# A change to a kernel

A Trainium2 kernel in raw Bass. Each change is traced through the code before it is run; then its result is given, and at the end why.

## The inputs

From the reference program:

~~~python
D_MODEL = 1024
BATCH = 1
SEQ = 1024
DEPTH = 1
DEC_BATCH = 8
DEC_SEQ = 4
PAST_LEN = 1024
PAGE_SIZE = 128
HEAD_DIM = 64
MIX_W = D_MODEL
ATT_W = MIX_W // 2
SB_HEADS = ATT_W // HEAD_DIM
SB_BIAS_INIT = -7.0
CONV_CH = MIX_W - ATT_W
CONV_WIDTH = 31
IN_W = 3 * ATT_W + 2 * CONV_CH
Q_BLOCK = 128
N_EXPERTS = 16
N_EXPERT_GROUPS = 4
EXPERTS_PER_GROUP = N_EXPERTS // N_EXPERT_GROUPS
TOP_K = 2
D_EXPERT = D_MODEL // 2
EPS = 1e-6
kernel_name = 'hymba_stickbreak_conformer_moe_step'
_drawn_inputs = setup_inputs
def setup_inputs(seed: int = 0) -> dict:
    key = jax.random.key(seed)
    ks = jax.random.split(key, 32)
    f32 = jnp.float32
    n_pages = PAST_LEN // PAGE_SIZE
    n_used = DEC_BATCH * n_pages
    n_pool = n_used + n_used // 4
    nrm = lambda k, shape, s: jax.random.normal(k, shape, f32) * s
    page_table = jax.random.permutation(ks[5], n_pool)[:n_used].reshape(DEC_BATCH, n_pages).astype(jnp.int32)
    return {
        'x_prompt': nrm(ks[0], (BATCH, SEQ, D_MODEL), 1.0),
        'x_sample': nrm(ks[1], (DEC_BATCH, DEC_SEQ, D_MODEL), 1.0),
        'cache_k': nrm(ks[2], (DEPTH, n_pool, PAGE_SIZE, SB_HEADS, HEAD_DIM), 1.0),
        'cache_v': nrm(ks[3], (DEPTH, n_pool, PAGE_SIZE, SB_HEADS, HEAD_DIM), 1.0),
        'state_conv': nrm(ks[4], (DEPTH, DEC_BATCH, CONV_WIDTH - 1, CONV_CH), 0.5),
        'page_table': page_table,
        'c_prompt': nrm(ks[6], (BATCH, D_MODEL), 1.0),
        'c_sample': nrm(ks[7], (DEC_BATCH, D_MODEL), 1.0),
        'w_ada': nrm(ks[8], (DEPTH, D_MODEL, 6 * D_MODEL), 0.5 * D_MODEL ** -0.5),
        'b_ada': nrm(ks[9], (DEPTH, 6 * D_MODEL), 0.02),
        'norm_mix': 1.0 + nrm(ks[10], (DEPTH, D_MODEL), 0.05),
        'norm_ffn': 1.0 + nrm(ks[11], (DEPTH, D_MODEL), 0.05),
        'w_in': nrm(ks[12], (DEPTH, D_MODEL, IN_W), D_MODEL ** -0.5),
        'q_norm': 1.0 + nrm(ks[13], (DEPTH, HEAD_DIM), 0.05),
        'k_norm': 1.0 + nrm(ks[14], (DEPTH, HEAD_DIM), 0.05),
        'sb_bias': SB_BIAS_INIT + nrm(ks[25], (DEPTH, SB_HEADS), 0.1),
        'conv_w': nrm(ks[15], (DEPTH, CONV_WIDTH, CONV_CH), CONV_WIDTH ** -0.5),
        'conv_b': nrm(ks[16], (DEPTH, CONV_CH), 0.02),
        'conv_ln_g': 1.0 + nrm(ks[17], (DEPTH, CONV_CH), 0.05),
        'conv_ln_b': nrm(ks[18], (DEPTH, CONV_CH), 0.02),
        'w_out': nrm(ks[19], (DEPTH, MIX_W, D_MODEL), MIX_W ** -0.5),
        'w_router': nrm(ks[20], (D_MODEL, N_EXPERTS), D_MODEL ** -0.5),
        'b_router': nrm(ks[21], (N_EXPERTS,), 0.01),
        'w_gate': nrm(ks[22], (DEPTH, N_EXPERTS, D_MODEL, D_EXPERT), D_MODEL ** -0.5),
        'w_up': nrm(ks[23], (DEPTH, N_EXPERTS, D_MODEL, D_EXPERT), D_MODEL ** -0.5),
        'w_down': nrm(ks[24], (DEPTH, N_EXPERTS, D_EXPERT, D_MODEL), D_EXPERT ** -0.5),
    }
def setup_inputs(seed=0):
    import zlib
    import numpy as np
    out = dict(_drawn_inputs(seed))
    spreads = {}
    factors = {'cache_k': 7.533,
     'cache_v': 5.912,
     'q_norm': 8.0,
     'sb_bias': 6.979,
     'conv_b': 5.156,
     'conv_ln_g': 4.128,
     'conv_ln_b': 8.0}
    for name, (base, spread) in spreads.items():
        noise = np.random.default_rng([zlib.crc32(name.encode()), seed]).standard_normal(out[name].shape)
        drawn = base * np.exp(spread * noise) if base else spread * noise
        out[name] = jnp.asarray(drawn.astype(out[name].dtype))
    for name, factor in factors.items():
        out[name] = (out[name] * factor).astype(out[name].dtype)
    return out
~~~

## The kernel

This version passes the check below. Parts that the changes do not touch are left out, as marked.

~~~python
from contextlib import ExitStack
import concourse.bass as bass
from concourse import mybir
F32 = mybir.dt.float32
BF16 = mybir.dt.bfloat16
I32 = mybir.dt.int32
ALU = mybir.AluOpType
ACT = mybir.ActivationFunctionType
AX_X = mybir.AxisListType.X
P = 128
EPS = 1e-6
NEG = -1.0e30
# ... lines 13 to 25 left out
def decoder_step(nc, x_prompt, x_sample, cache_k, cache_v, state_conv, page_table, c_prompt, c_sample,
# ... lines 27 to 30 left out
    SEQ, D = x_prompt.shape[1:]
    DB, DS = x_sample.shape[:2]
# ... lines 33 to 39 left out
    E, _, F = w_gate.shape[1:]
    EG = 4
    EPG = E // EG
    KD = D // P
    NTP = SEQ // P
# ... lines 45 to 48 left out
    NCHUNK = w_in.shape[2] // 512
    NADA = w_ada.shape[2] // D
    UR = P // 2
    MU = (2 * TOK + E * (UR - 1)) // UR
    UNITS_GROUP = (2 * TOK + E // EG * (UR - 1)) // UR
    MP = UNITS_GROUP + UNITS_GROUP % 2
    MT = MP + 4
    MB = MU // 2
    NC = MT + MB
    assert MB <= MP and UR <= NC and TOK // UR + 1 <= NC
    KF = F // P
    assert AW == 512 and CC == 512 and D == 1024 and PAGE == P and NS == 32 and F == 512
    NLATE = NADA - 2
    AC = D // 4
    mods_d = nc.dram_tensor("mods_d", [NLATE - 1, NS, D], F32).ap()
    qT_d = nc.dram_tensor("qT_d", [NPAIR, P, SEQ], F32).ap()
    kT_d = nc.dram_tensor("kT_d", [NPAIR, P, SEQ], F32).ap()
    h2_d = nc.dram_tensor("h2_d", [TOK, D], F32).ap()
    g2_d = nc.dram_tensor("g2_d", [NS, D], F32).ap()
    xp, xs = x_prompt[0], x_sample.rearrange("a b d -> (a b) d")
    yp, ys = y_prompt[0], y_sample.rearrange("a b d -> (a b) d")
    kp_out = new_k_prompt[0, 0].rearrange("n h d -> n (h d)")
    vp_out = new_v_prompt[0, 0].rearrange("n h d -> n (h d)")
    ks_out = new_k_sample[0].rearrange("b n h d -> (b n) (h d)")
    vs_out = new_v_sample[0].rearrange("b n h d -> (b n) (h d)")
    ck = cache_k[0].rearrange("n p h d -> n p (h d)")
    cv = cache_v[0].rearrange("n p h d -> n p (h d)")
    def rows_of(vec, parts, reps=1, width=None, offset=0):
        width = width or vec.shape[-1]
        return bass.AP(vec.tensor, vec.offset + offset, [[0, parts], [0, reps], [1, width]])
    ctx = ExitStack()
    with ctx:
        def sb(name, shape, dt=F32):
            return ctx.enter_context(nc.sbuf_tensor(name, shape, dt))
        def sem(name):
# ... lines 84 to 90 stand in the diff
        identf = sb("identf", [P, P])
        identb = sb("identb", [P, P], BF16)
        causal = sb("causal", [P, P], BF16)
        before = sb("before", [P, P], BF16)
        onesb = sb("onesb", [P, P], BF16)
        q_of_row = sb("q_of_row", [DS, H, DS], BF16)
        mean_of = sb("mean_of", [P, P])
        ones_row = sb("ones_row", [1, NS])
        mhalf = sb("mhalf", [P, 16])
        cT = sb("cT", [P, KD, NS])
        cw = sb("cw", [P, NCH, 36])
        bb = sb("bb", [P, H])
        nbb = sb("nbb", [P, H])
        bs = sb("bs", [P, 1])
        nbs = sb("nbs", [P, 1])
        pt = sb("pt", [1, DB * NPG], I32)
        st = sb("st", [P, 64])
        qTs = sb("qTs", [P, NPAIR, NS])
        kTs = sb("kTs", [P, NPAIR, NS])
        wr = sb("wr", [P, KD, E])
        br = sb("br", [P, E])
        NIDX = 4
        idx = sb("idx", [P, MT, NIDX], I32)
        w_slot = sb("w_slot", [P, MT])
        pass_i = sb("pass_i", [P, 2 * NT], I32)
        row_i = sb("row_i", [P, 2 * NT], I32)
        part_i = sb("part_i", [P, 1], I32)
        part = sb("part", [P, 1])
        slot_i = sb("slot_i", [P, 2 * NT], I32)
        wgt = sb("wgt", [P, 2, NT])
        pass_exp = sb("pass_exp", [P, 2 * MT], I32)
        NFIRST = 3
        first_exp = sb("first_exp", [P, 2 * NFIRST], I32)
        zero_exp = sb("zero_exp", [P, 2], I32)
        off_row = sb("off_row", [P, 2 * NT])
        n_pairs = sb("n_pairs", [P, 1], I32)
        NCAP = (TOK + UR - 1) // UR
        NG = 2
        ramp_i = sb("ramp_i", [P, NC + EG + E + NCAP + 2 * NT + 2 * NG], I32)
        ramp = sb("ramp", [P, NC + EG + E + NCAP + 2 * NT + 2 * NG])
        unit_no, g_rank = ramp[:, 0:NC], ramp[:, NC:NC + EG]
        e_rank, cap_no = ramp[:, NC + EG:NC + EG + E], ramp[:, NC + EG + E:NC + EG + E + NCAP]
        tile_1 = ramp[:, NC + EG + E + NCAP:NC + EG + E + NCAP + 2 * NT]
        first_no = ramp[:, NC + EG + E + NCAP + 2 * NT:]
        first_id = sb("first_id", [P, 2 * NT, 3, 2 * NG], BF16)
        x_col = sb("x_col", [P, 2], I32)
        NBT = 4
        NEB = 2
        row_no_i = sb("row_no_i", [P, P], I32)
        row_no = sb("row_no", [P, P])
        early_exp = sb("early_exp", [P, 1], I32)
        ex_col = sb("ex_col", [P, NEB], I32)
        eo_col = sb("eo_col", [P, NEB], I32)
        ew_slot = sb("ew_slot", [P, NEB])
        x_before = sb("x_before", [P, E, E])
        x_step = sb("x_step", [P, E])
        x_first = sb("x_first", [P, 1])
        e_parts_i = sb("e_parts_i", [P, 2, E], I32)
        e_parts = sb("e_parts", [P, 2, E])
        o_col = sb("o_col", [P, 2, NIDX - 1], I32)
        bank = ctx.enter_context(nc.psum_tensor("bank", [P, 8, 512], F32))
        flat = bank[:, :, :].rearrange("p b n -> p (b n)")
        NEARLY = 8
        ada = mid[:, :].rearrange("p (w k n) -> p w k n", w=2, k=KD)
        A0 = 20480
        w_in_sb = big[:, 0:A0].rearrange("p (k n) -> p k n", k=KD)
        c9 = big[0:1 + DB, A0:A0 + D]
        csig = big[0:1 + DB, A0 + D:A0 + 2 * D]
        mrow = mods[:, 0:2 * AC].rearrange("p (s n) -> p s n", s=2)
        brow = mods[:, 2 * AC:].rearrange("p (s n) -> p s n", s=2)
        taps_in = cvT[:, 0, 0:CC]
        state_in = cvT[:, 1:3, 0:CC]
        hrow = big[:, A0:A0 + 2 * D].rearrange("p (s n) -> p s n", s=2)
        hT = big[:, A0 + 2 * D:A0 + 4 * D].rearrange("p (s k n) -> p s k n", s=2, k=KD)
        qk_t = mid[:, 0:2048].rearrange("p (s n) -> p s n", s=2)
        v_t = mid[:, 2048:3072].rearrange("p (s n) -> p s n", s=2)
        glu_t = mid[:, 3072:4096].rearrange("p (s n) -> p s n", s=2)
        sg_t = mid[:, 4096:5120].rearrange("p (s n) -> p s n", s=2)
        sq_t = mid[:, 5120:6144]
        qT_t = mid[:, 6144:6656]
        kT_t = mid[:, 6656:7168]
        smp_qk = mid[:, 7168:7168 + 2 * P]
        smp_v = mid[:, 7168 + 2 * P:7168 + 3 * P]
        smp_glu = mid[:, 7168 + 3 * P:7168 + 4 * P]
        qkw = sb("qkw", [P, 2, HD])
        GX = TAIL + SEQ
        glu_x = low[:, 0:NCH * GX].rearrange("p (c n) -> p c n", c=NCH)
        SX = TAIL + DS
# ... lines 179 to 188 stand in the diff
        ln_d = big[:, 14336:14848]
        ln_s = [big[:, 19464:19976], big[:, 14848:15360], big[:, 19976:19976 + NS]]
        stage = big[:, 0:6144].rearrange("p (s w n) -> p s w n", s=2, w=3)
        WIDE = (SEQ, SEQ // 2)
        SG0 = (6144, 6144 + 2 * WIDE[0])
        sig = [[big[:, SG0[w] + h * WIDE[w]:SG0[w] + (h + 1) * WIDE[w]] for h in range(2)] for w in range(2)]
        KP0 = (9216, 9216 + 2 * (WIDE[0] + 1))
        keep = [[big[:, KP0[w] + h * (WIDE[w] + 1):KP0[w] + (h + 1) * (WIDE[w] + 1)] for h in range(2)]
                for w in range(2)]
        AT0 = (12296, 12296 + 2 * WIDE[0])
        aT = [[big[:, AT0[w] + h * WIDE[w]:AT0[w] + (h + 1) * WIDE[w]] for h in range(2)] for w in range(2)]
        O0 = 24576 - NPAIR * TOK
        oT = big[:, O0:].rearrange("p (c n) -> p c n", c=NPAIR)
        KS = PAST // 4
        KN = KS + DS
        S0 = 17416
        keep_s = big[:, S0:S0 + KN + 1]
        sig_s = big[:, S0 + 264:S0 + 264 + KN]
        aT_s = big[:, S0 + 528:S0 + 528 + 3 * P]
        o_all = big[:, S0 + 912:S0 + 912 + P]
        left = big[:, S0 + 1552:S0 + 1553]
        cv_tmp = big[:, S0 + 1560:S0 + 1560 + P]
        assert S0 + 1560 + P <= O0
        v_new = xt[0:DS, 1, 0:AW]
        q_bd = xt[:, 0, :].rearrange("p (b c n) -> p b c n", b=DB, c=NPAIR)
        strip_sum = sb("strip_sum", [P, P])
        own_rows = sb("own_rows", [P, NS])
        kT = mid[:, 0:NPAIR * PAST].rearrange("p (c n) -> p c n", c=NPAIR)
        k_pg = [v[:, n0 + g * AW:n0 + (g + 1) * AW]
                for v, n0 in ((big, 15368), (mid, NPAIR * PAST)) for g in range(NPG // 2)]
        v_pg = low[:, B0:B0 + NPG * AW].rearrange("p (g n) -> p g n", g=NPG)
        w_out_sb = mid[:, :].rearrange("p (k n) -> p k n", k=KD)
        h2T = big[:, 17416:19464].rearrange("p (s k n) -> p s k n", s=2, k=KD)
        sqx = mods[:, :]
        lgT = big[:, 20008:20008 + 2 * P].rearrange("p (s n) -> p s n", s=2)
        lg_strip = bank[:, 6, 2 * P:4 * P].rearrange("p (s n) -> p s n", s=2)
        assert 20008 + 2 * P <= O0 and NT * E <= 2 * P
        x1 = low[:, 0:3 * D].rearrange("p (t n) -> p t n", t=3)
        h2 = [low[:, 3 * D:4 * D], low[:, B0 + 3 * D:B0 + 4 * D]]
        mod2 = low[:, B0:B0 + 3 * D].rearrange("p (w n) -> p w n", w=3)
        gffn = h2[1]
        mod2_s = low[:, G0:G0 + 3 * AC].rearrange("p (w n) -> p w n", w=3)
        gffn_s = low[:, G0 + 3 * AC:G0 + 4 * AC]
        assert G0 >= 4 * D and G0 + 4 * AC <= B0 and B0 + 4 * D <= 9400
# ... lines 233 to 249 left out
        r_cmp = small(2 * MT * E)
        r_nt, r_end, r_from = small(E), small(E), small(E)
        r_gu, r_gm, r_half, r_cut, r_shift = small(EG), small(1), small(1), small(1), small(1)
        r_te, r_bu = small(2 * MT), small(MB)
        r_zero, r_ze = small(2, E), small(2)
        r_units = small(1)
        r_au = small(MT)
        r_slot, r_row, r_unit, r_up, r_w = (small(2 * NT) for _ in range(5))
        r_tok, r_far, r_smp, r_t2 = (small(MT) for _ in range(4))
        assert R0[0] <= 8192
# ... lines 260 to 282 left out
        assert EB0[0] <= 16384
        EB0[0] = 16384
        b_maskb = early((NBT + 1) * E, dt=BF16)
        shift_used = early(NT + 1, E, dt=BF16)
        shift_gone = early(NBT, E, dt=BF16)
        b_at = early(NBT, P, dt=BF16)
        b_id = early(NBT, 2, NEB, dt=BF16)
        b_at32 = early(NBT, P)
        b_tw = early(NBT, NEB)
        b_top, b_top_rank, b_used = early(1), early(1), early(1)
        b_exp, b_key, b_place = early(E), early(E), early(E)
        b_room = b_at32.rearrange("p a n -> p (a n)")
        b_next = b_room[:, 0:E * E].rearrange("p (e j) -> p e j", e=E)
        b_two, b_wrap = (b_room[:, E * E + 2 * E * j:E * E + 2 * E * (j + 1)].rearrange("p (w e) -> p w e", w=2) for j in range(2))
        b_own_parts = b_room[:, E * E + 4 * E:E * E + 4 * E + 2]
        assert EB0[0] <= 17416
        GONE = 32768.0
        at_row = low[:, 4 * D:4 * D + NT * UR].bitcast(BF16).rearrange("p (a n) -> p a n", n=UR)
        T0 = 4 * D + NT * UR
        tile_id = low[:, T0:T0 + NT * 3 * NC].bitcast(BF16).rearrange("p (a w n) -> p a w n", w=3, n=NC)
        T1 = T0 + NT * 3 * NC
        at_row32 = low[:, T1:T1 + 2 * NT * UR].rearrange("p (a n) -> p a n", n=UR)
        tile_w = low[:, T1 + 2 * NT * UR:T1 + 2 * NT * (UR + NC)].rearrange("p (a n) -> p a n", n=NC)
        assert T1 + 2 * NT * (UR + NC) <= 9400
        wts = big[:, :].rearrange("p (s n) -> p s n", s=2)
        wg_sb = wts[:, :, 0:4096].rearrange("p s (k n) -> p s k n", k=KD)
        wu_sb = wts[:, :, 4096:8192].rearrange("p s (k n) -> p s k n", k=KD)
        wd_sb = wts[:, :, 8192:12288].rearrange("p s (k n) -> p s k n", k=KF)
        cv_flat = cvT[:, :, :].rearrange("p c n -> p (c n)")
        xe = big[:, 12288:12288 + NEB * D].rearrange("p (s n) -> p s n", s=NEB)
        xeT = big[:, 14336:14336 + NEB * D].rearrange("p (s k n) -> p s k n", s=NEB, k=KD)
        acte = xt[:, :, F:2 * F]
        acteT = cv_flat[:, 0:NEB * F].rearrange("p (s k n) -> p s k n", s=NEB, k=KF)
        ye = cv_flat[:, NEB * F:NEB * F + NEB * D].rearrange("p (s n) -> p s n", s=NEB)
        xg = mid[:, 0:2048].rearrange("p (s n) -> p s n", s=2)
        xgT = mid[:, 2048:4096].rearrange("p (s k n) -> p s k n", s=2, k=KD)
        act_t = xt[:, :, 0:F]
        actT = mid[:, 5120:6144].rearrange("p (s k n) -> p s k n", s=2, k=KF)
        y_t = mid[:, 6144:8192].rearrange("p (s n) -> p s n", s=2)
        SP0 = 9400 - KD * F
        wg_next = low[:, SP0:].rearrange("p (k n) -> p k n", k=KD)
        assert SP0 >= 4 * D
        gate_row = low[:, 0:2 * D].rearrange("p (s n) -> p s n", s=2)
        xb = low[:, 2 * D:4 * D].rearrange("p (s n) -> p s n", s=2)
        xb_smp = cv_flat[:, 0:2 * D].rearrange("p (s n) -> p s n", s=2)
        settled = sem("settled")
        names = ("c_in const_in pool_const c_sig c_silu cT_ps cT_sb st_ps st_sb ada_used rows_done late_used "
                 "late_rows mod1_in modT_ps modT_sb qkw_in "
                 "x_sq x_var x_rstd h_ready hT_ps hT_sb mm_chunk sg_done glu_done qk_sq qk_var qk_rstd qk_scaled "
                 "qk_done v_done post_ps glu_sb q_sb k_sb qkT_st conv_st "
                 "qk_mm keep_done sig_done scan_done a_done at_ps at_sb pv_mm o_sb w_attn_in w_conv_in "
                 "kt_ps kt_act qbd_done s_mm s_keep s_sig eq_ready s_scan s_a s_at s_at_sb s_pv s_o_all s_o_ps s_o "
                 "h2T_sb lg_mm "
                 "tok_ready col_ready exp_ready tiles_ready "
                 "xg_ps xgT_sb xgT_hi g_mm u_mm g_sig g_act act_done aT_ps aT_sb y_mm y_done y_smp_done u_half g_half x1_st "
                 "v_in dve_c pool_c").split()
        S = {n: sem(n) for n in names}
        first = ("x_sq x_var x_rstd h_ready hT_ps hT_sb mm_chunk sg_done glu_done qk_sq qk_var qk_rstd qk_scaled "
                 "qk_done v_done post_ps glu_sb q_sb").split()
        third = ("ln_mean ln_cent ln_sq ln_var ln_dv ln_std ln_norm ln_sig ln_done mod2_in mix_mm x1_tmp x1_done "
                 "x2_sq x2_var x2_rstd h2_done h2_ps").split()
        S |= {n: S[m] for n, m in zip(third, first, strict=True)}
        routing = {"z_ready": ("s_scan", DB), "mask_ready": ("s_a", DB), "rank_ready": ("s_at", DB),
                   "part_ready": ("s_keep", 2 * DB), "hot_ready": ("s_at_sb", 2 * DB),
                   "row32_ready": ("s_o_all", DB), "slots_done": ("s_o_ps", DB)}
        merging = {"ln_sum": ("c_silu", 1), "ln_sum2": ("cT_ps", 2), "ln_diag": ("cT_sb", 2),
                   "grow_ps": ("cT_ps", 1), "grow_sb": ("cT_sb", 1), "ln_bc": ("st_ps", 3),
                   "conv_done": ("modT_ps", 2), "row_sum": ("modT_sb", 2), "first_in": ("c_in", 32),
                   "lgT_ps": ("c_sig", 1), "lgT_sb": ("rows_done", 2), "w_in_read": ("pool_const", 2),
                   "own_staged": ("ada_used", 32)}
        S |= {n: S[m] for n, (m, _) in (routing | merging).items()}
        MM_ALL = NCHUNK * NTP + 1
        counted = {"hT_sb": 2 * NT, "mm_chunk": MM_ALL, "post_ps": 3 * NT}
        N0 = {n: counted.get(m, NT) for n, m in zip(third, first, strict=True)}
        N0 |= {n: n0 for n, (_, n0) in (routing | merging).items()}
        ada_in = [sem(f"ada_in{i}") for i in range(NEARLY)]
        late_in = [sem(f"late_in{i}") for i in range(NLBUF)]
        brow_in = [sem(f"brow_in{i}") for i in range(2)]
        rows_stored = [sem(f"rows_stored{i}") for i in range(2)]
        x_in = [sem(f"x_in{i}") for i in range(2)]
        kv_st = [sem(f"kv_st{i}") for i in range(2)]
        stage_in = [sem(f"stage_in{i}") for i in range(2)]
        k_in = ada_in
        turned = 3 * NPAIR * NTP
        early_pass = {"e_z": (S["qk_mm"], turned), "e_exp": (S["keep_done"], turned), "e_mask": (S["scan_done"], turned),
                      "e_rank": (S["a_done"], turned), "e_sel": (S["at_ps"], turned), "e_hot": (S["at_sb"], turned),
# ... lines 369 to 376 stand in the diff
        EARLY = 16
        x1_st, X1_ST0 = (S["x1_st"], S["qkw_in"], S["mod1_in"]), (16, 0, 32)
        K0 = 16
        w_in_in = [sem(f"w_in_in{i}") for i in range(NCHUNK)] + [S["w_attn_in"], S["w_conv_in"], S["x1_st"]]
        h2_stored = [sem(f"h2_stored{i}") for i in range(2)]
        wg_in = [sem(f"wg_in{i}") for i in range(2)]
        wg_next_in = sem("wg_next_in")
        wu_in = [sem(f"wu_in{i}") for i in range(2)]
        wd_in = [sem(f"wd_in{i}") for i in range(2)]
        xg_in = [sem(f"xg_in{i}") for i in range(2)]
        xb_in = [sem(f"xb_in{i}") for i in range(2)]
        xb_smp_in = [sem(f"xb_smp_in{i}") for i in range(2)]
        smp_st = [sem(f"smp_st{i}") for i in range(2)]
        grow_in = [sem(f"grow_in{i}") for i in range(2)]
        out_st = [sem(f"out_st{i}") for i in range(2)]
        CHUNKS = (3, 4, 0, 1, 2)
# ... lines 393 to 402 stand in the diff
        LN_DIAGS = (4, 8, 9)
        XE_BANKS = ((7, 1), (2, 3))
        EG_BANK, EU_BANK, EA_BANK = (7, 2), (3, 5), (4, 5)
        EY_BANK = (6, 0)
        LAST_UP = (3, 0)
        FAR_ROW = 65536.0
        def settle(eng):
            eng.sem_inc(settled, 1)
        def stage_pair(eng, pair):
            s = pair % 2
            eng.dma_start(stage[:, s, 0, :], qT_d[pair]).then_inc(stage_in[s], 16)
            eng.dma_start(stage[:, s, 1, :], kT_d[pair]).then_inc(stage_in[s], 16)
            eng.dma_start(stage[:, s, 2, :].rearrange("p (b n) -> p b n", b=NTP),
                          vp_out[:, pair * P:(pair + 1) * P].rearrange("(b p) n -> p b n", p=P))\
                .then_inc(stage_in[s], 16)
        block = ctx.enter_context(nc.Block())
        QB_ORDER = [qb for i in range(NTP // 2) for qb in (NTP - 1 - i, i)]
        U = NPAIR * NTP
        CYCLES = U // 2
        assert NTP == 8 and NPG == 8 and DB == 8 and CYCLES == 2 * DB and KS == 2 * PAGE
        def unit(u):
            return u // NTP, QB_ORDER[u % NTP]
        def keys(u):
            return (QB_ORDER[u % NTP] + 1) * P
        SUB = [(u, b0, min(b0 + 4, QB_ORDER[u % NTP] + 1)) for u in range(U)
               for b0 in range(QB_ORDER[u % NTP] // 4 * 4, -1, -4)]
        assert all([SUB[3 * c + i][0] for i in range(3)] == [2 * c, 2 * c, 2 * c + 1] for c in range(CYCLES))
        def subs_before(u):
            return sum(k < u for k, _, _ in SUB)
        PAGES = {c: (list(range(8)) if c == 0 else list(range(4 * (c + 1), 4 * (c + 2))) if c + 1 < CYCLES else [])
                 for c in range(CYCLES)}
        ROUND = []
        for c in range(CYCLES):
            if c >= 1:
                ROUND += [("a", 2 * (3 * c - 1) + h) for h in range(2)]
# ... lines 438 to 446 left out
        def _(sp):
# ... lines 448 to 453 left out
            def load_bias(w):
                sp.dma_start(brow[:, w % 2, :], bass.AP(b_ada.tensor, w * D, [[AC, 4], [0, NS], [1, AC]]))\
                    .then_inc(brow_in[w % 2], 16)
# ... lines 457 to 464 left out
            def load_late(n):
                w, k = 2 + n // KD, n % KD
                if n >= NLBUF:
                    sp.wait_ge(S["late_used"], n - NLBUF + 1)
                sp.dma_start(ada_late_sb[:, n % NLBUF, :], w_ada[0, k * P:(k + 1) * P, w * D:(w + 1) * D])\
                    .then_inc(late_in[n % NLBUF], 16)
# ... lines 471 to 507 left out
            assert n_const[0] == 16 * N_CONST
            sp.wait_ge(S["modT_ps"], 2)
            for n in range(NLBUF):
                load_late(n)
# ... lines 512 to 540 left out
                sp.dma_start(stage[:, 0, 0, 0:n], qT_d[0, :, 0:n]).then_inc(stage_in[0], 16)
                sp.dma_start(stage[:, 0, 2, 0:n].rearrange("p (b n) -> p b n", b=NTP - 1),
                             vp_out[0:n, 0:P].rearrange("(b p) n -> p b n", p=P)).then_inc(stage_in[0], 16)
            def store_sample():
                s = NTP % 2
                sp.wait_ge(S["qk_done"], NT)
                sp.dma_start(ks_out.rearrange("b (j n) -> j b n", j=4), smp_qk[:, P:2 * P]).then_inc(kv_st[s], 16)
                sp.wait_ge(S["v_done"], NT)
                sp.dma_start(vs_out.rearrange("b (j n) -> j b n", j=4), smp_v).then_inc(kv_st[s], 16)
                for j in range(4):
                    sp.dma_start(bass.AP(new_conv_sample.tensor, (TAIL - DS) * CC + j * P,
                                         [[TAIL * CC, DB], [CC, DS], [1, P]]),
                                 smp_glu[NS * j:NS * (j + 1), :]).then_inc(S["conv_st"], 16)
            def store_mods(w):
                sp.wait_ge(S["late_rows"], w - 1)
                dst = mods_d[w - 2] if w < NADA - 1 else g2_d
                sp.dma_start(dst.rearrange("b (j n) -> j b n", j=4), mrow[:, w % 2, :])\
                    .then_inc(rows_stored[w % 2], 16)
            def pages_of(b):
                return [sp.value_load(pt[0:1, bass.ds(b * NPG + g, 1)], min_val=0, max_val=NPOOL - 1) for g in range(NPG)]
            def load_keys(b, pages):
                for g in range(NPG):
                    sp.wait_ge(S["kt_ps"], 8 * b + g + 1)
                    sp.dma_start(k_pg[g], ck[bass.ds(pages[g], 1), :, :].rearrange("a p n -> (a p) n"))\
                        .then_inc(k_in[g], 16)
            def load_values(b, pages):
                sp.wait_ge(S["s_pv"], b + 1)
                for g in range(NPG):
                    sp.dma_start(v_pg[:, g, :], cv[bass.ds(pages[g], 1), :, :].rearrange("a p n -> (a p) n"))\
                        .then_inc(S["v_in"], 16)
                sp.wait_ge(kv_st[0], 32 * 5)
                sp.dma_start(v_new, vs_out[bass.ds(b * DS, DS), :]).then_inc(S["v_in"], 16)
            for t in range(NT):
                if t >= 1:
                    load_x(t + 2)
# ... lines 576 to 585 stand in the diff
                    store_kv(t - 1)
                    if t == NTP:
                        stage_first()
                    store_turned(t - 1)
# ... lines 590 to 597 stand in the diff
            load_keys(0, pages)
            store_sample()
            store_mods(NADA - 1)
            load_values(0, pages)
            load_keys(1, pages_1)
            load_values(1, pages_1)
            with sp.Fori(2, DB) as b:
                pages = pages_of(b)
                load_keys(b, pages)
                load_values(b, pages)
            def load_x2(t):
                s = t % 2
                if t >= 2:
                    sp.wait_ge(S["x1_done"], N0["x1_done"] + t - 1)
                if t < NTP:
                    sp.dma_start(xt[:, s, :], xp[t * P:(t + 1) * P, :]).then_inc(x_in[s], 16)
                else:
                    sp.dma_start(xt[:, s, 0:AC], xs.rearrange("b (j n) -> j b n", j=4)).then_inc(x_in[s], 16)
            def store_x1(t):
                sp.wait_ge(S["x1_done"], N0["x1_done"] + t + 1)
                if t < NTP:
                    sp.dma_start(yp[t * P:(t + 1) * P, :], x1[:, t % 3, :]).then_inc(x1_st[t % 3], 16)
                else:
                    sp.dma_start(ys.rearrange("b (j n) -> j b n", j=4), x1[:, t % 3, 0:AC]).then_inc(x1_st[t % 3], 16)
            def store_h2(t):
                sp.wait_ge(S["h2_done"], N0["h2_done"] + t + 1)
                if t < NTP:
                    sp.dma_start(h2_d[t * P:(t + 1) * P, :], h2[t % 2]).then_inc(h2_stored[t % 2], 16)
                else:
                    sp.dma_start(h2_d[SEQ:TOK, :].rearrange("b (j n) -> j b n", j=4), h2[t % 2][:, 0:AC])\
                        .then_inc(h2_stored[t % 2], 16)
            for landed in rows_stored:
                sp.wait_ge(landed, 8 * NLATE)
            sp.wait_ge(S["qkT_st"], 32 * NTP)
            sp.wait_ge(S["conv_st"], 16 * 5)
# ... lines 633 to 644 left out
            for w in range(3):
                base = ((2, 4, 3)[w] - 2) * NS * D
                for j in range(4):
                    sp.dma_start(mod2_s[NS * j:NS * (j + 1), w, :],
                                 bass.AP(mods_d.tensor, base + D + AC * j, [[D, DB], [0, DS], [1, AC]]))\
                        .then_inc(S["mod2_in"], 16)
            sp.dma_start(gffn_s, bass.AP(norm_ffn.tensor, 0, [[AC, 4], [0, NS], [1, AC]])).then_inc(S["mod2_in"], 16)
# ... lines 652 to 674 left out
            sp.dma_start(gate_row[:, 0, :], bass.AP(g2_d.tensor, 0, [[0, P], [1, D]])).then_inc(S["e_grow_in"], 16)
# ... lines 676 to 679 left out
            def half_of(w_sb, w_d, x, new, h):
                src = w_d[0, bass.ds(new, 1), :, :].rearrange("a (k p) n -> p (a k) n", p=P)
                if w_sb is wd_sb:
                    return w_sb[:, x, :, 512 * h:512 * (h + 1)], src[:, :, 512 * h:512 * (h + 1)]
                return w_sb[:, x, KD // 2 * h:KD // 2 * (h + 1), :], src[:, KD // 2 * h:KD // 2 * (h + 1), :]
            def load_half(w_sb, w_d, arrived, h, new, held, xs=(0, 1)):
                for x in xs:
                    dst, src = half_of(w_sb, w_d, x, new[x], h)
                    if held[x] is None:
# ... lines 689 to 704 left out
            sp.wait_ge(S["e_y"], N0["e_y"] + 2 * NEB)
# ... lines 706 to 708 left out
            sp.dma_start(wg_next, w_gate[0, bass.ds(e1[1], 1), :, :].rearrange("a (k p) n -> p (a k) n", p=P)).then_inc(wg_next_in, 16)
# ... lines 710 to 740 left out
        def _(pool):
# ... lines 742 to 754 left out
            for m in (identf, identb):
                ins = pool.affine_select(out=m[:, :], in_=m[:, :], compare_op=ALU.not_equal, fill=1.0, base=0,
                                         pattern=[[-1, P]], channel_multiplier=1)
                if m is identf:
# ... lines 759 to 765 left out
            for v, base, step in ((ramp_i[:, 0:NC], 0, 1), (ramp_i[:, NC:NC + EG], EG, -1),
# ... lines 767 to 771 left out
                                  (ramp_i[:, NC + EG + E + NCAP + 2 * NT + NG:], MT, 1)):
                pool.iota(v, pattern=[[step, v.shape[1]]], base=base, channel_multiplier=0)
            pool.iota(row_no_i[:, :], pattern=[[1, P]], base=0, channel_multiplier=0)
# ... lines 775 to 870 left out
            def gather_x(t, s, cols):
                pool.tensor_copy(x_col[:, s:s + 1], idx[:, bass.ds(t, 1), 0]).then_inc(S["col_ready"], 1)
# ... lines 873 to 876 left out
            def gather_out(t, s, cols, before=None):
                pool.tensor_copy(o_col[:, s, :], idx[:, bass.ds(t, 1), 1:].rearrange("p a n -> p (a n)"))\
# ... lines 879 to 883 left out
                if before is not None:
# ... lines 885 to 888 left out
                if before is not None:
# ... lines 890 to 901 left out
            for s in range(NEB):
                pool.wait_ge(S["e_done"], N0["e_done"] + s + 1)
# ... lines 904 to 940 left out
        def _(act):
# ... lines 942 to 949 left out
            nc.scalar.activation(grow, bank[:, 1, 0:AC], ACT.Copy).then_inc(S["grow_sb"], 1)
# ... lines 951 to 962 left out
            def evac_hT(t, halves=(0, 1)):
# ... lines 964 to 966 left out
                if t >= 2:
                    act.wait_ge(S["mm_chunk"], NCHUNK * (t - 1))
# ... lines 969 to 1022 left out
            for t in range(NTP):
# ... lines 1024 to 1026 left out
                act.wait_ge(S["mm_chunk"], NCHUNK * t + 2)
# ... lines 1028 to 1036 left out
                act.wait_ge(S["mm_chunk"], NCHUNK * t + 4)
# ... lines 1038 to 1042 left out
                act.wait_ge(S["mm_chunk"], NCHUNK * t + 5)
# ... lines 1044 to 1105 left out
            def sigmoids_s(b):
# ... lines 1107 to 1109 left out
                for dst, scale, bias, done in ((keep_s, -(HD ** -0.5), nbs, "s_keep"), (sig_s, HD ** -0.5, bs, "s_sig")):
# ... lines 1111 to 1175 left out
            def square(t):
# ... lines 1177 to 1179 left out
                n, at, squares = (D, 4, sqx) if t < NTP else (AC, 5, ln_s[0])
# ... lines 1181 to 1197 left out
            def evac_acte(s):
                act.wait_ge(S["e_aps"], N0["e_aps"] + s + 1)
                nc.scalar.activation(acteT[:, s, :, :], bank[:, EA_BANK[s], :].rearrange("p (k n) -> p k n", k=KF), ACT.Copy)\
                    .then_inc(S["e_asb"], 1)
# ... lines 1202 to 1283 left out
        def _(pe):
# ... lines 1285 to 1300 left out
            def ada_block(out_bank, chunk, k):
                for j in range(4):
                    mm = pe.matmul(bank[NS * j:NS * (j + 1), out_bank, 0:AC], cT[:, k, :],
                                   chunk[:, j * AC:(j + 1) * AC], start=(k == 0), stop=(k == KD - 1))
# ... lines 1305 to 1323 left out
            def ada_late(n):
                w, k = 2 + n // KD, n % KD
                if k == 0:
                    pe.wait_ge(S["late_rows" if w >= 3 else "v_done"], w - 2 if w >= 3 else 1)
                pe.wait_ge(late_in[n % NLBUF], 16 * (n // NLBUF) + 16)
                ada_block(2, ada_late_sb[:, n % NLBUF, :], k).then_inc(S["late_used"], 1)
# ... lines 1330 to 1369 left out
            def sample_chunks():
# ... lines 1371 to 1375 left out
                w_of = w_in_sb.rearrange("p k (w j n) -> p k w j n", w=NCHUNK, j=4)
# ... lines 1377 to 1408 left out
                if k % (KD // 2) == 0:
                    pe.wait_ge(S["hT_sb"], 2 * k // KD + 1)
                pe.wait_ge(w_in_in[k], 16)
                for n, cc in enumerate(CHUNKS):
                    if k == KD // 2 - 1 and n == 3:
                        ada_early(1, 0)
                        ada_early(1, 1)
                    mm = pe.matmul(bank[:, cc, :], hT[:, 0, k, :], w_in_sb[:, k, cc * 512:(cc + 1) * 512],
                                   start=(k == 0), stop=(k == KD - 1))
                    if k == KD - 1:
                        mm.then_inc(S["mm_chunk"], 1)
                if k == KD - 2:
                    turn_h(1)
            for t in range(1, NTP):
                s = t % 2
                pe.wait_ge(S["hT_sb"], 2 * t + 2)
                for n, (cc, freed) in enumerate(zip(CHUNKS, ("glu_done", "glu_done", "qk_scaled", "qk_scaled",
                                                             "v_done"))):
                    pe.wait_ge(S[freed], t)
                    if cc < 2:
                        pe.wait_ge(S["qk_sq"], t)
                    if cc == 4:
                        pe.wait_ge(S["sg_done"], t)
                        pe.wait_ge(S["v_done"], t)
                    if cc == 2:
                        pe.wait_ge(S["sg_done"], t + 1)
                    for k in range(KD):
                        mm = pe.matmul(bank[:, 4 if cc == 2 else cc, :], hT[:, s, k, :], w_in_sb[:, k, cc * 512:(cc + 1) * 512],
                                       start=(k == 0), stop=(k == KD - 1))
                    mm.then_inc(S["mm_chunk"], 1)
                    if t == 1 and n == 0:
                        turn_taps()
                    if n == 1:
                        turn_post(t - 1)
                    if n == 2:
# ... lines 1444 to 1451 stand in the diff
            pe.wait_ge(S["qk_var"], NT)
            pe.wait_ge(S["late_rows"], NADA - 2)
            pe.wait_ge(S["mm_chunk"], MM_ALL)
            pe.sem_inc(S["kt_ps"], 8)
            pe.sem_inc(S["s_pv"], 1)
            def scores(i):
                u, b0, b1 = SUB[i]
                pair, qb = unit(u)
                s, n = pair % 2, (b1 - b0) * P
                if u % NTP == 0 and b1 > qb:
                    pe.wait_ge(stage_in[s], 48 * (pair // 2 + 1))
                if u == 0:
                    pe.wait_ge(S["own_staged"], N0["own_staged"] + 3)
                if i >= 2:
                    pe.wait_ge(S["sig_done"], 2 * (i - 1))
                own = b1 > qb
                for h in range(2):
                    mm = pe.matmul(bank[:, 2 * (i % 2) + h, 0:n], stage[64 * h:64 * h + 64, s, 0, qb * P:(qb + 1) * P],
                                   stage[64 * h:64 * h + 64, s, 1, b0 * P:b1 * P], start=True, stop=not own)
                    if not own:
                        mm.then_inc(S["qk_mm"], 1)
                if own:
                    for h in range(2):
                        pe.matmul(bank[:, 2 * (i % 2) + h, n - P:n], identb[:, :], causal[:, :],
                                  start=False, stop=True).then_inc(S["qk_mm"], 1)
            def turn_bank_free(item):
                at = ROUND.index(item)
                if at >= 2:
                    kind, n = ROUND[at - 2]
                    if kind == "a":
                        pe.wait_ge(S["at_sb"], n + 1)
                    elif kind == "k":
                        pe.wait_ge(S["kt_act"], n + 1)
                    else:
                        pe.wait_ge(S["ln_cent"], N0["ln_cent"] + 1)
# ... lines 1487 to 1616 left out
            def mix_sample():
# ... lines 1618 to 1620 left out
                for k in range(KD):
                    cat = oT if k < NPAIR else cvT
                    for j in range(4):
                        mm = pe.matmul(bank[NS * j:NS * (j + 1), 0, 0:AC], cat[:, k % NPAIR, SEQ:TOK],
                                       w_out_sb[:, k, AC * j:AC * (j + 1)], start=(k == 0), stop=(k == KD - 1))
# ... lines 1626 to 1709 left out
            def early_down(s, w):
                pe.wait_ge(S["e_asb"], N0["e_asb"] + s + 1)
# ... lines 1712 to 1715 left out
                mm.then_inc(S["e_y"], 1)
# ... lines 1717 to 1829 left out
            pe.wait_ge(S["e_asb"], N0["e_asb"] + NEB)
# ... lines 1831 to 1833 left out
            to_slots(bank[:, 3, 0:MT].unsqueeze(1), at_row32, lambda a: tile_w[:, a, :].unsqueeze(1), MT)
            pe.wait_ge(S["hot_ready"], N0["hot_ready"] + 3)
            pe.wait_ge(S["part_ready"], N0["part_ready"] + 1)
            to_slots(bank[:, 2, 0:2 * MT].rearrange("p (w n) -> p w n", w=2), at_row, lambda a: tile_id[:, a, 0:2, :], MT)
            pe.wait_ge(S["xgT_sb"], 1)
            pe.wait_ge(S["xgT_hi"], 1)
            pe.wait_ge(S["e_done"], N0["e_done"] + NEB)
# ... lines 1841 to 1846 left out
            def step(t, d, nth, gates=None):
# ... lines 1848 to 1857 left out
                if gates is not None:
# ... lines 1859 to 1870 left out
            step(0, 0, 1, (wg_sb[:, 0, :, :], wg_next))
# ... lines 1872 to 1876 left out
            def last_up(hf, k0, k1):
                f = slice(F // 2 * hf, F // 2 * (hf + 1))
# ... lines 1879 to 1913 left out
        def _(dve):
# ... lines 1915 to 1926 left out
            def sample_hT():
                t = NT - 1
                dve.wait_ge(S["hT_ps"], t + 1)
                dve.wait_ge(S["mm_chunk"], NCHUNK * (t - 1))
# ... lines 1931 to 1939 left out
            def late_rows(w):
                dve.wait_ge(S["late_used"], KD * (w - 1))
                dve.wait_ge(brow_in[w % 2], 16 * (w // 2))
                if w >= 4:
                    dve.wait_ge(rows_stored[w % 2], 16)
                V.tensor_tensor(mrow[:, w % 2, :], bank[:, 2, 0:AC], brow[:, w % 2, :], ALU.add)\
                    .then_inc(S["late_rows"], 1)
            def early_rows(hf):
# ... lines 1948 to 1951 left out
                V.scalar_tensor_tensor(mrow[:, 1, half], bank[:, 5 * hf, P:2 * P], 1.0, grow[:, half], ALU.add, ALU.mult)\
# ... lines 1953 to 1982 left out
            for t in range(NTP):
                s = t % 2
                dve.wait_ge(S["sg_done"], t + 1)
                dve.wait_ge(S["mm_chunk"], NCHUNK * t + 2)
# ... lines 1987 to 2079 left out
            def stick_s(b):
# ... lines 2081 to 2091 left out
                dve.wait_ge(S["s_sig"], 2 * b + 2)
# ... lines 2093 to 2126 left out
            assert TAPS_BY[-1] == CW - 5
# ... lines 2128 to 2191 left out
            c.put(V.tensor_copy(row_no[:, :], row_no_i[:, :]))
            c.put(V.tensor_scalar(e_parts_i[:, 0, :], row_no_i[:, 0:E], EPG.bit_length() - 1, None, ALU.arith_shift_right))
            c.put(V.tensor_scalar(e_parts_i[:, 1, :], row_no_i[:, 0:E], EPG - 1, None, ALU.bitwise_and))
# ... lines 2195 to 2207 left out
            def merged(t):
                n = D if t < NTP else AC
# ... lines 2210 to 2219 left out
            def normed(t):
                s = t % 2
                n, m2 = (D, mod2) if t < NTP else (AC, mod2_s)
# ... lines 2223 to 2338 left out
            def expert_order():
# ... lines 2340 to 2346 left out
                c.put(V.tensor_tensor(x_before[:, :, :], row(b_place, E, E), b_place.unsqueeze(2).broadcast_to([P, E, E]),
# ... lines 2348 to 2362 left out
            def early_combine(s):
                dve.wait_ge(S["e_y"], N0["e_y"] + 2 * s + 2)
                dve.wait_ge(xb_in[s], EARLY)
                dve.wait_ge(S["e_grow_in"], N0["e_grow_in"] + 16)
# ... lines 2367 to 2370 left out
                V.tensor_tensor(ye[:, s, :], ye[:, s, :], xb[:, s, :], ALU.add).then_inc(S["e_done"], 1)
# ... lines 2372 to 2453 left out
            op(V.tensor_tensor(n_before, x_before[:, :, :], row(r_nt, E, E), ALU.mult))
# ... lines 2455 to 2480 left out
            c.put(V.tensor_scalar(r_shift, r_cut, -1.0, float(MT), ALU.mult, ALU.add))
# ... lines 2482 to 2550 left out
            c.put(V.tensor_scalar(r_au, unit_no[:, 0:MT], r_half, None, ALU.min))
# ... lines 2552 to 2570 left out
            c.put(V.tensor_copy(w_slot[0:UR, :], bank[0:UR, 3, 0:MT]))
            c.put(V.tensor_copy(w_slot[UR:, 0:MB], bank[UR:, 3, 0:MB]))
            dve.wait_ge(S["slots_done"], N0["slots_done"] + 3)
            for half, n in ((slice(0, UR), MT), (slice(UR, P), MB)):
                c.put(V.tensor_copy(r_tok[half, 0:n], bank[half, 2, 0:n]))
            for half, n in ((slice(0, UR), MT), (slice(UR, P), MB)):
                c.wait(back=1)
                c.put(V.scalar_tensor_tensor(r_tok[half, 0:n], bank[half, 2, MT:MT + n], float(P), r_tok[half, 0:n],
# ... lines 2579 to 2584 left out
            c.put(V.tensor_copy(idx[:, :, 0], r_t2))
# ... lines 2586 to 2591 left out
            c.put(V.tensor_copy(idx[:, :, 1], r_far))
            c.wait(back=1)
            c.put(V.tensor_copy(idx[:, :, 2], r_t2))
            c.wait()
            op(V.tensor_scalar(idx[:, :, 3], idx[:, :, 2], DS.bit_length() - 1, None, ALU.arith_shift_right))
            op(V.tensor_copy(r_t2, idx[:, :, 3]))
            op(V.scalar_tensor_tensor(r_t2, r_t2, 1.0, r_smp, ALU.add, ALU.mult))
            op(V.tensor_copy(idx[:, :, 3], r_t2))
            dve.sem_inc(S["tok_ready"], 1)
            experts_of(MT, pass_exp)
# ... lines 2602 to 2645 left out
            for hf in range(2):
                dve.wait_ge(S["u_mm"], last + 1 + hf)
                settle(dve)
                f = slice(F // 2 * hf, F // 2 * (hf + 1))
# ... lines 2650 to 2688 left out
~~~

## The check

Each version is built for the chip and then run in the instruction-level simulator with its race detector on. The run must end, and the outputs must be finite and agree with the reference within bounds. A version can fail by a data race, a semaphore race, a deadlock, NaN or inf, wrong values, a read of memory that it has not written, or a refusal by the build. The simulator fills memory that was never written with NaN and refuses most reads of bytes that still belong to an earlier tile.

## Change 1, to the kernel above

~~~diff
--- before.py
+++ after.py
@@ -84,7 +84,7 @@
             return ctx.enter_context(nc.semaphore(name))
         big = sb("big", [P, 24576])
         mid = sb("mid", [P, 8192])
-        low = sb("low", [P, 9400])
+        low = sb("low", [P, 9912])
         cvT = sb("cvT", [P, NCH, TOK])
         xt = sb("xt", [P, 2, D])
         mods = sb("mods", [P, D])
@@ -179,10 +179,11 @@
         G0 = NCH * GX
         glu_s = low[:, G0:G0 + NCH * DB * SX].rearrange("p (c b n) -> p c b n", c=NCH, b=DB)
         B0 = G0 + NCH * DB * SX
-        NLBUF = 3
+        NLBUF = 4
         ada_late_sb = low[:, B0:B0 + NLBUF * D].rearrange("p (s n) -> p s n", s=NLBUF)
         modT = low[:, B0 + NLBUF * D:B0 + NLBUF * D + 4 * P].rearrange("p (w c n) -> p w c n", w=2, c=2)
-        grow = low[:, B0 + NLBUF * D + 4 * P:B0 + NLBUF * D + 4 * P + AC]
+        grow = x_before[:, :, :].rearrange("p e j -> p (e j)")
+        assert E * E == AC and B0 + NLBUF * D + 4 * P <= 9912
         early_row = low[0:1, B0:B0 + 3 * D]
         ln_a = big[:, 15368:17416].rearrange("p (c n) -> p c n", c=NCH)
         ln_b = big[:, 12288:14336].rearrange("p (c n) -> p c n", c=NCH)
@@ -369,8 +370,8 @@
                       "e_hot32": (S["kt_act"], DB * NPG), "e_slots": (S["kt_ps"], 8 + DB * NPG), "e_col": (S["qbd_done"], 1),
                       "e_xps": (S["s_mm"], DB), "e_xsb": (S["s_pv"], DB + 1), "e_gu": (S["late_used"], NLATE * KD),
                       "e_sig": (stage_in[0], 96), "e_act": (stage_in[1], 96), "e_aps": (brow_in[0], 32),
-                      "e_asb": (brow_in[1], 32), "e_y": (late_in[2], 160), "e_done": (S["s_sig"], 2 * DB),
-                      "e_grow_in": (late_in[0], 176)}
+                      "e_asb": (brow_in[1], 32), "e_y": (late_in[2], 128), "e_done": (S["s_sig"], 2 * DB),
+                      "e_grow_in": (late_in[0], 128)}
         S |= {n: m for n, (m, _) in early_pass.items()}
         N0 |= {n: n0 for n, (_, n0) in early_pass.items()}
         e_w_in, E_W0 = ada_in[0:3], 16 + 16 * DB
@@ -393,10 +394,9 @@
         N_CONST = 16
         LN_AT = {1: 0, 2: 3}
         MODS_DONE = (3, 5, 7, NT)
-        def late_chunk(t, n):
-            q = NCHUNK * (t - 1) + n
-            w, k = divmod(q, KD + 1)
-            return w * KD + k if 1 <= t < NTP and k < KD else None
+        def late_chunks(t, n):
+            w, k = divmod(NCHUNK * (t - 1) + n, KD + 1)
+            return [w * KD + k + 1 - NLBUF + i for i in range(NLBUF)] if 1 <= t < NTP and k in (3, 7) else []
         LN_COLS = [(c0, min(512, TOK - c0)) for c0 in range(0, TOK, 512)]
         LN_SUMMED = (1, 3, 2)
         LN_BLOCKS = [[(i, min(P, n - i)) for i in range(0, n, P)] for _, n in LN_COLS]
@@ -576,10 +576,9 @@
                 for w in {0: (2, 3), MODS_DONE[0]: (4,), MODS_DONE[1]: (5,)}.get(t, ()):
                     sp.wait_ge(S["late_rows" if w >= 4 else "rows_done"], w - 3 if w >= 4 else 2)
                     load_bias(w)
-                after = [late_chunk(t, n) for n in range(NCHUNK)]
-                loads = [None if m is None or m + NLBUF >= NLATE * KD else m + NLBUF for m in after]
-                if loads[0] is not None:
-                    load_late(loads[0])
+                loads = [[m + NLBUF for m in late_chunks(t, n) if m + NLBUF < NLATE * KD] for n in range(NCHUNK)]
+                for m in loads[0]:
+                    load_late(m)
                 if t == NTP:
                     pages, pages_1 = pages_of(0), pages_of(1)
                 if t >= 1:
@@ -590,8 +589,8 @@
                 if t == 2:
                     sp.dma_start(new_conv_sample[0, :, 0:TAIL - DS, :], state_conv[0, :, DS:TAIL, :])\
                         .then_inc(S["conv_st"], 16)
-                for m in loads[1:]:
-                    if m is not None:
+                for n in range(1, NCHUNK):
+                    for m in loads[n]:
                         load_late(m)
                 if t in MODS_DONE[:-1]:
                     store_mods(2 + MODS_DONE.index(t))
@@ -1444,8 +1443,8 @@
                         turn_h(t + 1)
                     if t == 1 and n >= 3:
                         turn_state(n - 3)
-                    if late_chunk(t, n) is not None:
-                        ada_late(late_chunk(t, n))
+                    for m in late_chunks(t, n):
+                        ada_late(m)
             sample_chunks()
             turn_post(NTP - 1)
             turn_post(NTP)
~~~

### Trace

1. Hunks in order.
 - Hunk 1: `low` goes from [P, 9400] to [P, 9912] F32, 512 more columns.
 - Hunk 2: `NLBUF` 3 to 4. `ada_late_sb` becomes four slots of 1024 columns and `modT` shifts. `grow` moves from `low` to `x_before`, and an assert is added.
 - Hunk 3: `N0` of `e_y` on `late_in[2]` goes 160 to 128, and of `e_grow_in` on `late_in[0]` 176 to 128.
 - Hunk 4: `late_chunk` becomes `late_chunks`, a list of four chunks at k = 3 and k = 7.
 - Hunks 5 and 6: SP issues the loads from lists.
 - Hunk 7: PE runs `ada_late` over a list.

2. Layout constants. NCH = 4, GX = 30 + 1024 = 1054, so G0 = 4216. SX = 34, so NCH*DB*SX = 4*8*34 = 1088 and B0 = 5304. The late slots cover 5304..9400, and `modT` covers 9400..9912. The new assert reads 5304 + 4096 + 512 = 9912 <= 9912 and holds. E*E = 256 = AC holds too, and the rearranged `x_before` is [P, 256] F32, the width of the old `grow`.

3. Does the batching cover all late chunks? q = 5(t-1)+n runs 0..34 and divmod by 9 gives k = 3 or 7 at q = 3, 7, 12, 16, 21, 25, 30, 34.
 - q = 3 (t=1, n=3) gives w = 0, k = 3 and chunks 0..3.
 - q = 16 (t=4, n=1) gives w = 1, k = 7 and chunks 12..15.
 - q = 34 (t=7, n=4) gives w = 3, k = 7 and chunks 28..31.
 Each of the 32 = NLATE*KD chunks appears once and in ascending order.

4. Can the loads deadlock against PE? Four loads are issued up front, for chunks 0..3. At t = 1 SP issues 4..7, each waiting `late_used` >= n-3, that is 1..4, which PE supplies at q = 3 from the first four loads alone. At q = 7 PE waits `late_in[0]` >= 16*1+16 = 32, which load 4 supplies. The final loads 28..31 wait for 25..28, produced at q = 30, before q = 34 needs them. Chunk 8 waits `late_rows` as before. No cycle shows in these lines.

5. Do the semaphore bases agree? With four slots each `late_in` receives eight loads: 8*16 = 128. That matches both `N0` values. The old ones, 11 loads (176) and 10 loads (160), match the old constants, so the bases were recomputed consistently. One semaphore more is likely no trouble, since the listed names and arrays come to about 140 of the 256 on the core, of which some are reserved.

6. Slot 3 of the late buffer, columns 8376..9400, is overlaid later by `v_pg`, which is `low[:, B0:B0 + 4096]`. `load_values` waits `s_pv` >= 1. PE raises that with `pe.sem_inc(S["s_pv"], 1)` after `pe.wait_ge(S["late_rows"], NADA - 2)`, so every late matmul has finished reading. `modT` now lies outside all four slots.

7. `grow` in `x_before`: ACT writes it at `nc.scalar.activation(grow, ...)` and DVE reads it in `early_rows`. The printed write of `x_before` is in `expert_order`, on DVE, long after `early_rows`. The uses are far apart, and early rows must be done before `hT` is complete. Nothing printed puts a second writer earlier.

8. SBUF total. Per partition: `big` 98304, `mid` 32768, `low` 39648, `cvT` 16896, `xt` 8192, `mods` 4096, together 199904 bytes. The small tensors printed add up to about 12612 bytes (among them `cT` 1024, `x_before` 1024, `ramp` with `ramp_i` 984, `idx` 640 with MT = 40). The total is about 212516 against about 212,800 usable, leaving about 300 bytes. Some dozen tensors of 4 to 72 bytes would take nearly all of that if padded to 32 bytes. How the allocator pads is not shown, so this stays a possible refusal and no more.

9. Which other views depend on the width of `low`? Those with explicit ends keep their meaning, among them `glu_x`, `glu_s`, `x1`, `h2`, `mod2`, `at_row`, `tile_id`, `at_row32`, `tile_w`, `gate_row`, `xb`. One view has an open end:
 `SP0 = 9400 - KD * F`
 `wg_next = low[:, SP0:].rearrange("p (k n) -> p k n", k=KD)`
 Neither line is in the diff. SP0 = 9400 - 4096 = 5304. Before, `low[:, 5304:]` had 4096 columns and gave [128, 8, 512]. Now it has 9912 - 5304 = 4608 columns. As 4608 / 8 = 576 exactly, the rearrange succeeds and `wg_next` is [128, 8, 576].

10. Who uses `wg_next`? SP issues `sp.dma_start(wg_next, w_gate[0, bass.ds(e1[1], 1), :, :].rearrange("a (k p) n -> p (a k) n", p=P))`. The source is [128, 8, 512], which is 4096 elements per partition, while the destination names 4608. The shapes differ in the last dimension and in total count, neither side has a size-1 dimension to stretch, and no slice to F is printed. A copy whose two patterns describe different element counts is not a well-formed transfer, so the builder should reject it while the program is being constructed. The added `assert` and `assert SP0 >= 4 * D` (5304 >= 4096) do not intercept the mismatch earlier.

11. Could it instead build and compute wrongly? PE uses `(wg_sb[:, 0, :, :], wg_next)` as gate weights in `step(0, 0, 1, ...)`; the body is left out. With the K stride now 576, a transfer filled linearly would put rows in the wrong places. That only matters if the DMA's shape check were absent.

12. Weighing. The chunk order, load waits, semaphore bases and overlays all hold. The open-ended `low[:, SP0:]` has silently widened by 512 columns, and its DMA then has 576 against 512 per K block. That is met on every schedule, during construction and before any simulation. The tight SBUF total leads to the same class of failure. The forecast is a refusal by the build.

Verdict before the run: the build refuses it (chance of passing: 4 in 100).

### Result

The version was refused by the build.

~~~text
AssertionError: ran out of SBUF while allocating tensor strip_sum (dt.float32[128, 128]); need 512B, have 448B (base=228896, top=229344)
  line 2685, in kernel: decoder_step(nc, *args)
  line 215, in decoder_step: strip_sum = sb("strip_sum", [P, P])
  line 82, in sb: return ctx.enter_context(nc.sbuf_tensor(name, shape, dt))
~~~

## Trying a fix

Step 8 found it: the 2048 bytes added to `low` leave 448 at base 228896, below top 229344, where `strip_sum` needs 512. Restoring 9400 columns returns them and cures step 9's `wg_next`; `modT` needs 512 columns elsewhere, so it takes the last row of `cvT`, likely idle then.

~~~diff
--- before.py
+++ after.py
@@ -85,5 +85,5 @@
         big = sb("big", [P, 24576])
         mid = sb("mid", [P, 8192])
-        low = sb("low", [P, 9912])
+        low = sb("low", [P, 9400])
         cvT = sb("cvT", [P, NCH, TOK])
         xt = sb("xt", [P, 2, D])
@@ -182,7 +182,7 @@
         NLBUF = 4
         ada_late_sb = low[:, B0:B0 + NLBUF * D].rearrange("p (s n) -> p s n", s=NLBUF)
-        modT = low[:, B0 + NLBUF * D:B0 + NLBUF * D + 4 * P].rearrange("p (w c n) -> p w c n", w=2, c=2)
+        modT = cvT[:, NCH - 1, CC:CC + 4 * P].rearrange("p (w c n) -> p w c n", w=2, c=2)
         grow = x_before[:, :, :].rearrange("p e j -> p (e j)")
-        assert E * E == AC and B0 + NLBUF * D + 4 * P <= 9912
+        assert E * E == AC and B0 + NLBUF * D <= 9400 and CC + 4 * P <= TOK
         early_row = low[0:1, B0:B0 + 3 * D]
         ln_a = big[:, 15368:17416].rearrange("p (c n) -> p c n", c=NCH)
~~~

The allocation returns to that of the passing kernel, four late slots end exactly at column 9400, and `wg_next` is again [128, 8, 512]. `modT` misses `taps_in` and `state_in`, which use rows 0 to 2 of `cvT`. The main risk is a left-out convolution write to row 3 without an ordered wait on the last `modT` read; an early write to `x_before` is a smaller one. Chance of passing: 77 in 100.

The patched version failed with a data race.

~~~text
RaceCondition: Single-core race (core 0)
WRITE(cvT) without proper synchronization with prior op READ(cvT) which is DVE instruction #396, but this WRITE is only synchronized with DVE instructions through #395.
Prior Instruction I-8592 : DVE TensorTensor wait:S[dve_c]>=354 out=[dt.float32@big_set+23040:[[24576, 128], [128, 4], [1, 32]]] in=[dt.float32@big_set+23040:[[24576, 128], [128, 4], [1, 32]], dt.float32@cvT_set+3809:[[4224, 128], [32, 4], [1, 8], [0, 4]]] op=AluOpType.add  update:S[hT_sb]++1
[cut]
~~~

### A second try, on top of the first

The first fault is gone, since allocation and build pass, but the patch fell short: `cvT` is not idle while `modT` lives. Instruction I-8592, DVE #396, is the sample tile's shift: it adds `cvT` from element 3809, inside the moved `modT` (3680 to 4192), and raises `hT_sb`. A later WRITE to `cvT` is ordered only through #395. Its engine and columns are in the cut part; likely a convolution step that begins once its own inputs exist. `modT` therefore needs columns that no convolution writes. It goes back to `low[:, 9400:9912]`, and the 2048 bytes are repaid by laying six routing tables there. Printed writes of `idx`, `row_no` and `e_parts_i`, and the `experts_of` call for `pass_exp`, come after the mixing projections; those of `e_parts` and `x_step` likely do. `wg_next` then needs the closed end that step 9 asks for.

~~~diff
--- before.py
+++ after.py
@@ -85,5 +85,5 @@
         big = sb("big", [P, 24576])
         mid = sb("mid", [P, 8192])
-        low = sb("low", [P, 9400])
+        low = sb("low", [P, 9912])
         cvT = sb("cvT", [P, NCH, TOK])
         xt = sb("xt", [P, 2, D])
@@ -111,6 +111,7 @@
         br = sb("br", [P, E])
         NIDX = 4
-        idx = sb("idx", [P, MT, NIDX], I32)
-        w_slot = sb("w_slot", [P, MT])
+        assert MT * NIDX == 160 and 2 * MT == 80 and E == 16
+        idx = low[:, 9400:9560].bitcast(I32).rearrange("p (t n) -> p t n", n=NIDX)
+        w_slot = low[:, 9848:9848 + MT]
         pass_i = sb("pass_i", [P, 2 * NT], I32)
         row_i = sb("row_i", [P, 2 * NT], I32)
@@ -119,5 +120,5 @@
         slot_i = sb("slot_i", [P, 2 * NT], I32)
         wgt = sb("wgt", [P, 2, NT])
-        pass_exp = sb("pass_exp", [P, 2 * MT], I32)
+        pass_exp = low[:, 9560:9640].bitcast(I32)
         NFIRST = 3
         first_exp = sb("first_exp", [P, 2 * NFIRST], I32)
@@ -138,5 +139,5 @@
         NEB = 2
         row_no_i = sb("row_no_i", [P, P], I32)
-        row_no = sb("row_no", [P, P])
+        row_no = low[:, 9640:9768]
         early_exp = sb("early_exp", [P, 1], I32)
         ex_col = sb("ex_col", [P, NEB], I32)
@@ -144,8 +145,8 @@
         ew_slot = sb("ew_slot", [P, NEB])
         x_before = sb("x_before", [P, E, E])
-        x_step = sb("x_step", [P, E])
+        x_step = low[:, 9768:9784]
         x_first = sb("x_first", [P, 1])
-        e_parts_i = sb("e_parts_i", [P, 2, E], I32)
-        e_parts = sb("e_parts", [P, 2, E])
+        e_parts_i = low[:, 9784:9816].bitcast(I32).rearrange("p (w e) -> p w e", w=2)
+        e_parts = low[:, 9816:9848].rearrange("p (w e) -> p w e", w=2)
         o_col = sb("o_col", [P, 2, NIDX - 1], I32)
         bank = ctx.enter_context(nc.psum_tensor("bank", [P, 8, 512], F32))
@@ -182,7 +183,7 @@
         NLBUF = 4
         ada_late_sb = low[:, B0:B0 + NLBUF * D].rearrange("p (s n) -> p s n", s=NLBUF)
-        modT = cvT[:, NCH - 1, CC:CC + 4 * P].rearrange("p (w c n) -> p w c n", w=2, c=2)
+        modT = low[:, B0 + NLBUF * D:B0 + NLBUF * D + 4 * P].rearrange("p (w c n) -> p w c n", w=2, c=2)
         grow = x_before[:, :, :].rearrange("p e j -> p (e j)")
-        assert E * E == AC and B0 + NLBUF * D <= 9400 and CC + 4 * P <= TOK
+        assert E * E == AC and B0 + NLBUF * D + 4 * P <= 9912
         early_row = low[0:1, B0:B0 + 3 * D]
         ln_a = big[:, 15368:17416].rearrange("p (c n) -> p c n", c=NCH)
@@ -322,5 +323,5 @@
         y_t = mid[:, 6144:8192].rearrange("p (s n) -> p s n", s=2)
         SP0 = 9400 - KD * F
-        wg_next = low[:, SP0:].rearrange("p (k n) -> p k n", k=KD)
+        wg_next = low[:, SP0:SP0 + KD * F].rearrange("p (k n) -> p k n", k=KD)
         assert SP0 >= 4 * D
         gate_row = low[:, 0:2 * D].rearrange("p (s n) -> p s n", s=2)
~~~

`modT` again shares no byte with `cvT`, so the reported race cannot recur. The tables and `w_slot` take 488 of the 512 new columns, so the kernel stands 96 bytes above the passing one, which may or may not fit. Further risks are a left-out early write to a moved table, which would race with `modT`, and an integer view that a register load refuses. Together these leave the outcome open. Chance of passing: 60 in 100.

The patched version passed the check.

The run confirms that the version fits and runs clean in the check (the patched version was not run on a chip). The patch cures the fault and keeps four late slots and batches of four. "the 2048 bytes are repaid by laying six routing tables there" is false: seven tensors move, 1952 bytes. "after the mixing projections" is unproven for `row_no` and `e_parts_i`, written before `def merged`. Both tries guessed at left-out lines. The `wg_next` bound was not tested alone.

## Why change 1 failed

The rule is that the allocator refuses the first tensor that does not fit between its base and the top, so 512 more F32 columns in `low` are charged to a small tensor far below. Moving `grow` into `x_before` frees no bytes outside `low`. Before the change, `low = sb("low", [P, 9400])` left that room. The first try showed a second rule: two buffers may share columns only where each write of one is ordered after every earlier use of the other.

On a chip. The build refuses this version, so no program exists and nothing reaches a chip.

The trace in hindsight. The right outcome was forecast from a wrong main cause. Steps 9, 10 and 12 rested on `low[:, SP0:]`, but the build stopped earlier, so the DMA of 576 against 512 was never reached. Both tries gave the view 512 columns per K block again; whether the builder would reject the mismatch stays open.

Step 8 held the real cause, but "Some dozen tensors" is short: 19 printed small ones need padding to 32 B. They add 452 B, more than the about 300 B left, and `ramp`, `ramp_i` and `first_id` add 56 B more, 508 B in all. "a possible refusal and no more" was therefore too weak, and step 12 should have put the space total first. The padding was a guess there.

To carry over. When a change widens an SBUF tensor, round every tensor up to 32 B and compare the new sum with the limit before looking at later lines. Here the message puts the base before `strip_sum` at 226848 without the added 2048 bytes, so 2496 bytes were free there, and `strip_sum` and `own_rows` need 640 of them.
